# A change to a kernel

A Trainium2 kernel in Tile. Each change is traced through the code before it is run; then its result is given, and at the end why.

## The inputs

From the reference program:

~~~python
D_MODEL = 1024
BATCH = 1
SEQ = 1024
DEPTH = 1
FOX_HEADS = 8
FOX_HEAD_DIM = 64
FOX_WIDTH = FOX_HEADS * FOX_HEAD_DIM
Q_BLOCK = 128
GLA_HEADS = 4
GLA_KEY_DIM = 64
GLA_VAL_DIM = 128
GLA_K_WIDTH = GLA_HEADS * GLA_KEY_DIM
GLA_V_WIDTH = GLA_HEADS * GLA_VAL_DIM
GLA_GATE_RANK = 16
GLA_TAU = 16.0
GLA_CHUNK = 64
POOL_WINDOWS = (2, 4, 8, 16)
POOL_GROUPS = len(POOL_WINDOWS)
POOL_GROUP_DIM = 128
POOL_WIDTH = POOL_GROUPS * POOL_GROUP_DIM
N_BRANCHES = 3
RMS_EPS = 1e-6
IN_SPLITS = (FOX_WIDTH, FOX_WIDTH, FOX_WIDTH, FOX_HEADS,
             GLA_K_WIDTH, GLA_K_WIDTH, GLA_V_WIDTH, GLA_GATE_RANK,
             POOL_WIDTH,
             FOX_WIDTH, GLA_V_WIDTH, POOL_WIDTH,
             N_BRANCHES * D_MODEL)
IN_WIDTH = sum(IN_SPLITS)
kernel_name = 'hybrid_fox_gla_pool_gated_block'
_drawn_inputs = setup_inputs
def setup_inputs(seed: int = 0) -> dict:
    key = jax.random.key(seed)
    ks = jax.random.split(key, 18)
    f32 = jnp.float32
    def nrm(k, shape, std):
        return jax.random.normal(k, shape, f32) * std
    return {
        'x': nrm(ks[0], (BATCH, SEQ, D_MODEL), 1.0),
        'c': nrm(ks[1], (BATCH, D_MODEL), 1.0),
        'w_ada': nrm(ks[2], (DEPTH, D_MODEL, 3 * D_MODEL), 0.5 * D_MODEL ** -0.5),
        'b_ada': nrm(ks[3], (DEPTH, 3 * D_MODEL), 0.01),
        'g_pre': 1.0 + nrm(ks[4], (DEPTH, D_MODEL), 0.1),
        'g_post': 1.0 + nrm(ks[5], (DEPTH, D_MODEL), 0.1),
        'w_in': nrm(ks[6], (DEPTH, D_MODEL, IN_WIDTH), D_MODEL ** -0.5),
        'b_forget': 2.0 + nrm(ks[7], (DEPTH, FOX_HEADS), 0.5),
        'w_gla_gate': nrm(ks[8], (DEPTH, GLA_GATE_RANK, GLA_K_WIDTH), GLA_GATE_RANK ** -0.5),
        'b_gla_gate': nrm(ks[9], (DEPTH, GLA_K_WIDTH), 0.1),
        'g_gla_norm': 1.0 + nrm(ks[10], (DEPTH, GLA_V_WIDTH), 0.1),
        'w_pool': nrm(ks[11], (DEPTH, POOL_GROUPS, POOL_GROUP_DIM, POOL_GROUP_DIM), POOL_GROUP_DIM ** -0.5),
        'pool_scale': 1.0 + nrm(ks[12], (DEPTH, POOL_WIDTH), 0.1),
        'w_br_fox': nrm(ks[13], (DEPTH, FOX_WIDTH, D_MODEL), FOX_WIDTH ** -0.5),
        'w_br_gla': nrm(ks[14], (DEPTH, GLA_V_WIDTH, D_MODEL), GLA_V_WIDTH ** -0.5),
        'w_br_pool': nrm(ks[15], (DEPTH, POOL_WIDTH, D_MODEL), POOL_WIDTH ** -0.5),
        'w_out': nrm(ks[16], (DEPTH, D_MODEL, D_MODEL), D_MODEL ** -0.5),
    }
def setup_inputs(seed=0):
    import zlib
    import numpy as np
    out = dict(_drawn_inputs(seed))
    spreads = {}
    factors = {'b_ada': 4.411, 'b_gla_gate': 5.77, 'g_gla_norm': 2.82, 'pool_scale': 3.156}
    for name, (base, spread) in spreads.items():
        noise = np.random.default_rng([zlib.crc32(name.encode()), seed]).standard_normal(out[name].shape)
        drawn = base * np.exp(spread * noise) if base else spread * noise
        out[name] = jnp.asarray(drawn.astype(out[name].dtype))
    for name, factor in factors.items():
        out[name] = (out[name] * factor).astype(out[name].dtype)
    return out
~~~

## The kernel

This version passes the check below. Parts that the changes do not touch are left out, as marked.

~~~python
from contextlib import ExitStack
import concourse.bass as bass
import concourse.tile as tile
from concourse import bass_utils, mybir
from concourse.masks import make_identity
from concourse._compat import with_exitstack
F32 = mybir.dt.float32
F32R = mybir.dt.float32r
U32 = mybir.dt.uint32
AF = mybir.ActivationFunctionType
ALU = mybir.AluOpType
AX = mybir.AxisListType
PSUM = bass.MemoryType.PSUM
P = 128
S = 1024
D = 1024
HALF = 512
NK = D // P
EPS = 1e-6
C_FQ, C_FK, C_FV, C_FF = 0, 512, 1024, 1536
C_GQ, C_GK, C_GV, C_LR = 1544, 1800, 2056, 2568
C_PU, C_ZF, C_ZG, C_ZP, C_M = 2584, 3096, 3608, 4120, 4632
@with_exitstack
def kernel_body(
# ... lines 25 to 27 left out
    c: bass.AP,
    w_ada: bass.AP,
    b_ada: bass.AP,
    g_pre: bass.AP,
# ... lines 32 to 44 left out
):
    nc = tc.nc
    V, A, G, T = nc.vector, nc.scalar, nc.gpsimd, nc.tensor
    def pool(name, bufs=1, side="left", space=None):
        kw = dict(name=name, bufs=bufs, reuse_waits="tile")
        if space is not None:
            kw["space"] = space
        else:
            kw["side"] = side
        return tc.tile_pool(**kw)
    def open_pool(name, **kw):
        stack = ExitStack()
        return stack.enter_context(pool(name, **kw)), stack
    def after(later, earlier):
        tc.add_manual_dep(later.ins, earlier.ins.name,
                          mybir.DependencyInfo(mybir.DependencyClass.NoSync, mybir.DependencyReason.DATA),
                          reason="issue order")
    def halves():
        return ((0, slice(0, HALF)), (1, slice(HALF, S)))
    cst = ctx.enter_context(pool("cst"))
    wp, wp_stack = open_pool("wp")
    ps_acc = ctx.enter_context(pool("ps_acc", bufs=2, space=PSUM))
    BANKS = {"a": 2, "b": 1, "c": 2, "d": 1}
    def bank(tag, name, shape=(P, HALF)):
        if tag == "acc":
            return ps_acc.tile(list(shape), F32, tag="acc", name=name, bufs=2)
        return ps_acc.tile(list(shape), F32, tag=tag, name=name, bufs=BANKS[tag])
    dram = ctx.enter_context(tc.tile_pool(name="dram", bufs=1, space=bass.MemoryType.DRAM))
    def spill(name, n):
        return [dram.tile([P, S], F32, tag=f"{name}{j}", name=f"{name}{j}") for j in range(n)]
# ... lines 75 to 80 left out
    fc_dram = dram.tile([8, S], F32, tag="fc_d", name="fc_d")
    v_dram = [dram.tile([S, 256], F32, tag=f"v_d{b}", name=f"v_d{b}") for b in range(2)]
    hp, hp_stack = open_pool("hp")
    def const(shape, name, dt=F32):
        return cst.tile(shape, dt, tag=name, name=name)
    def split(raw, hi, lo, scale=1.0, E=None):
        i = A.activation(hi, raw, AF.Copy, scale=scale)
        if scale == 1.0:
            j = (E or V).tensor_tensor(out=lo, in0=raw, in1=hi.bitcast(F32), op=ALU.subtract)
        else:
            j = V.scalar_tensor_tensor(
                out=lo, in0=raw, scalar=scale, in1=hi.bitcast(F32), op0=ALU.mult, op1=ALU.subtract
            )
        return i, j
    def wtile(tag, name, dt=F32R, shape=(P, NK, P)):
        return wp.tile(list(shape), dt, tag=tag, name=name, bufs=1 if tag == "wr" else 3)
    def load_w(src, name):
        raw = wtile("wr", f"wr_{name}", F32)
        nc.sync.dma_start(raw, src.rearrange("(k p) e -> p k e", p=P))
        hi, lo = wtile("wh", f"wh_{name}"), wtile("wl", f"wl_{name}")
        split(raw, hi, lo)
        return hi, lo
    def load_w_in(col, name):
        return load_w(w_in[0, :, col : col + P], name)
    def load_w_256(src, name):
        parts = []
        for kh in range(2):
            rows = src[kh * 512 : (kh + 1) * 512, :].rearrange("(k p) e -> p k e", p=P)
            raw = wtile("wr", f"wr_{name}{kh}", F32, (P, 4, 256))
            nc.sync.dma_start(raw, rows)
            hi, lo = (wtile(t, f"{t}_{name}{kh}", shape=(P, 4, 256)) for t in ("wh", "wl"))
            split(raw, hi, lo)
            parts.append((hi, lo))
        return parts
    def mm3(ps, wh, wl, rh, rl, first, last):
        T.matmul(ps, wh, rh, start=first, stop=False)
        T.matmul(ps, wh, rl, start=False, stop=False)
        T.matmul(ps, wl, rh, start=False, stop=last)
    hh, hl = [], []
    def proj_T(col, name, evac, tag_pool=None):
        wh, wl = load_w_in(col, name)
        for i, hs in halves():
            ps = ps_acc.tile([P, HALF], F32, tag="acc", name=f"ps_{name}{i}")
            for k in range(NK):
                mm3(ps, wh[:, k, :], wl[:, k, :], hh[k][:, hs], hl[k][:, hs], k == 0, k == NK - 1)
            with tc.high_priority():
                evac(i, hs, ps)
    def proj_N256(col, name, evac):
        parts = load_w_256(w_in[0, :, col : col + 256], name)
        for st in range(S // P):
            sl = slice(st * P, (st + 1) * P)
            ps = ps_acc.tile([P, 256], F32, tag="acc", name=f"ps_{name}{st}")
            for k in range(NK):
                wh, wl = parts[k // 4]
                wh, wl = wh[:, k % 4, :], wl[:, k % 4, :]
                T.matmul(ps, hh[k][:, sl], wh, start=(k == 0), stop=False)
                T.matmul(ps, hh[k][:, sl], wl, start=False, stop=False)
                T.matmul(ps, hl[k][:, sl], wh, start=False, stop=(k == NK - 1))
            with tc.high_priority():
                evac(st, ps)
    shr, shr_stack = open_pool("shr", side="right")
    XT = ["x0", "x1", "x2", "x3", "x4", "x5"]
    GT = ["g0", "g1", "g2", "g3"]
    def sh(tag, name, shape=(P, S), dt=F32):
        return shr.tile(list(shape), dt, tag=tag, name=name, bufs=3 if tag == "t" else 1)
    for tag in GT + XT + ["t"] * 3:
        sh(tag, f"{tag}_")
    gq, gk, cum = [None] * 2, [None] * 2, [None] * 2
    gla_c, gla_c_stack = open_pool("gla_c", side="right")
    gmask = gla_c.tile([P, 6, 64], F32, tag="gmask", name="gmask")
    sel4 = gla_c.tile([P, 4, P], F32R, tag="sel4", name="sel4")
    wg_sb = gla_c.tile([16, 256], F32, tag="wg_sb", name="wg_sb")
    ident = const([P, P], "ident")
    make_identity(nc, ident)
    c32 = const([P, 1], "c32")
    G.memset(c32, 1.0 / 32.0)
    one_col = const([P, 1], "one_col")
    V.memset(one_col, 1.0)
    colv = const([P, 64], "colv")
    b_f = const([64, 1], "b_f")
    V.memset(b_f, 0.0)
    sc = const([P, NK], "sc")
    modc = const([P, 3, NK], "modc")
    LV = [16, 8, 4, 2]
    G.memset(gmask, 1.0)
# ... lines 166 to 168 left out
        G.affine_select(out=m, in_=m, pattern=[[-2 * b, n], [0, b]], base=0, channel_multiplier=1,
                        compare_op=ALU.is_ge, fill=0.0)
        G.affine_select(out=m, in_=m, pattern=[[2 * b, n], [0, b]], base=b - 1, channel_multiplier=-1,
                        compare_op=ALU.is_ge, fill=0.0)
    for li, top in ((4, 1), (5, 0)):
        m = gmask[:, li, :]
        G.affine_select(out=m, in_=m, pattern=[[-2, 64]], base=0, channel_multiplier=1,
                        compare_op=ALU.is_ge, fill=0.0)
        G.affine_select(out=m, in_=m, pattern=[[2, 64]], base=top, channel_multiplier=-1,
                        compare_op=ALU.is_ge, fill=0.0)
    for h in range(4):
        V.tensor_copy(sel4[:, h, :], ident[:, 32 * h : 32 * h + 1].to_broadcast([P, P]))
    st_pool, st_stack = open_pool("start", side="right")
    vec = st_pool.tile([32, P], F32, tag="vec", name="vec")
    vec2 = st_pool.tile([10, P], F32, tag="vec2", name="vec2")
    def rows(eng, tile_, dst, n, src):
        eng.dma_start(tile_[dst : dst + n, :], src.rearrange("o (t p) -> (o t) p", p=P))
    rows(nc.scalar, vec, 0, 8, c)
    rows(nc.scalar, vec, 8, 16, b_ada[:, 0 : 2 * D])
    rows(nc.scalar, vec, 24, 8, g_pre)
    wa = []
    def load_wa(kt):
        parts = []
        for z in range(2):
            col = z * D + kt * P
            t = sh((GT + ["t"] * 3)[(2 * kt + z) % 7], f"wa{kt}{z}", (P, NK, P))
            nc.sync.dma_start(t, w_ada[0, :, col : col + P].rearrange("(k p) e -> p k e", p=P))
            parts.append(t)
        wa.append(parts)
    xn = [st_pool.tile([P, D], F32, tag=f"xn{st}", name=f"xn{st}") for st in range(8)]
    def load_x(st):
        nc.sync.dma_start(xn[st], x[0, st * P : (st + 1) * P, :])
    for st in range(4):
        load_x(st)
    load_wa(0)
    for st in range(4, 8):
        load_x(st)
    xT = [hp.tile([P, S], F32, tag=(f"hl{k + 1}" if k < 7 else "hh7"), name=f"xT{k}") for k in range(NK)]
    ss = st_pool.tile([P, 8], F32, tag="ss", name="ss")
    def norm_x(hf):
        hs = slice(hf * HALF, (hf + 1) * HALF)
        sl = slice(4 * hf, 4 * hf + 4)
        for st in range(4 * hf, 4 * hf + 4):
            junk = hp.tile([P, D], F32, tag=f"hh{5 + st % 2}", name=f"junk{st}")
            if st % 2 == 0:
                A.activation(junk, xn[st], AF.Square, accum_out=ss[:, st : st + 1])
            else:
                V.tensor_tensor_reduce(out=junk, in0=xn[st], in1=xn[st], scale=1.0, scalar=0.0,
                                       op0=ALU.mult, op1=ALU.add, accum_out=ss[:, st : st + 1])
        V.tensor_scalar(out=ss[:, sl], in0=ss[:, sl], scalar1=1.0 / D, scalar2=EPS, op0=ALU.mult, op1=ALU.add)
        A.activation(ss[:, sl], ss[:, sl], AF.Sqrt)
        V.reciprocal(ss[:, sl], ss[:, sl])
        pR = bank("da"[hf], f"pR{hf}", (P, 4, P))
        for j in range(4):
            T.matmul(pR[:, j, :], ss[:, 4 * hf + j : 4 * hf + j + 1].to_broadcast([P, P]), ident, start=True, stop=True)
        A.copy(rT[:, hs], pR.rearrange("p a b -> p (a b)"))
    def transpose_x(hf, k0, k1):
        hs = slice(hf * HALF, (hf + 1) * HALF)
        for kt in range(k0, k1):
            px = bank((("a", "a", "c", "c"), ("c", "c", "acc", "acc"))[hf][kt % 4], f"px{kt}{hf}")
            for j in range(4):
                T.transpose(px[:, j * P : (j + 1) * P], xn[4 * hf + j][:, kt * P : (kt + 1) * P], ident)
            if kt % 2 == 0:
                A.copy(xT[kt][:, hs], px)
            else:
                V.tensor_copy(xT[kt][:, hs], px)
    def start_w(col, name, tags):
        raw = wtile(("wh", "wl")[name == "gk0"], f"wr_{name}", F32)
        nc.sync.dma_start(raw, w_in[0, :, col : col + P].rearrange("(k p) e -> p k e", p=P))
        hi = sh(tags[0], f"wh_{name}", (P, NK, P), F32R)
        lo = sh(tags[1], f"wl_{name}", (P, NK, P), F32R)
        return raw, hi, lo
    def split_w(w, k0, k1):
        raw, hi, lo = w
        split(raw[:, k0:k1, :], hi[:, k0:k1, :], lo[:, k0:k1, :])
    def modulation(kt):
        if kt > 0 and kt + 2 < NK:
            load_wa(kt + 2)
        pr = bank("b", f"pr{kt}", (P, 2, P))
        for z in range(2):
            for k in range(NK):
                j = k % 4
                T.matmul(pr[32 * j : 32 * j + 32, z, :], sc[:, k : k + 1].to_broadcast([P, 32]), wa[kt][z][:, k, :],
                         start=(k < 4), stop=(k >= 4))
        ar = st_pool.tile([P, 2, P], F32, tag="ar", name=f"ar{kt}", bufs=2)
        A.copy(ar, pr)
        pt = bank("d", f"pt{kt}", (P, 2, P))
        for j in range(2):
            T.transpose(pt[:, j, :], ar[:, j, :], ident)
        mc = st_pool.tile([P, 2], F32, tag="mc", name=f"mc{kt}", bufs=2)
        V.tensor_reduce(mc, pt.rearrange("p a (g r) -> p a g r", r=32)[:, :, :, 0], axis=AX.X, op=ALU.add)
        V.tensor_tensor(out=modc[:, 0, kt : kt + 1], in0=mc[:, 0:1], in1=bsh[:, kt : kt + 1], op=ALU.add)
        V.tensor_tensor(out=mc[:, 1:2], in0=mc[:, 1:2], in1=bsc[:, kt : kt + 1], op=ALU.add)
        V.scalar_tensor_tensor(out=modc[:, 1, kt : kt + 1], in0=mc[:, 1:2], scalar=1.0,
                               in1=gpre[:, kt : kt + 1], op0=ALU.add, op1=ALU.mult)
    def modulate(kt):
        hh.append(hp.tile([P, S], F32R, tag=f"hh{kt}", name=f"hh{kt}"))
        hl.append(hp.tile([P, S], F32R, tag=f"hl{kt}", name=f"hl{kt}"))
        for hf, hs in halves():
            E = V if kt < 2 else G
            E.tensor_tensor(out=xT[kt][:, hs], in0=xT[kt][:, hs], in1=rT[:, hs], op=ALU.mult)
            ht = st_pool.tile([P, HALF], F32, tag="ht", name=f"ht{kt}{hf}", bufs=3)
            V.tensor_scalar(out=ht, in0=xT[kt][:, hs], scalar1=modc[:, 1, kt : kt + 1],
                            scalar2=modc[:, 0, kt : kt + 1], op0=ALU.mult, op1=ALU.add)
            split(ht, hh[kt][:, hs], hl[kt][:, hs])
    transpose_x(0, 0, NK)
    rT = st_pool.tile([P, S], F32, tag="xn0", name="rT")
    pc = bank("d", "pc", (P, 32))
    T.transpose(pc, vec, ident[0:32, 0:32])
    V.tensor_copy(colv[:, 0:32], pc)
    cv, bsh, bsc, gpre = colv[:, 0:8], colv[:, 8:16], colv[:, 16:24], colv[:, 24:32]
    th8 = st_pool.tile([P, 8], F32, tag="th8", name="th8")
    A.activation(th8, cv, AF.Tanh, scale=0.5)
    sc8 = st_pool.tile([P, 8], F32, tag="sc8", name="sc8")
    V.scalar_tensor_tensor(out=sc8, in0=th8, scalar=1.0, in1=cv, op0=ALU.add, op1=ALU.mult)
    V.tensor_scalar(out=sc, in0=sc8, scalar1=0.5, scalar2=None, op0=ALU.mult)
    norm_x(0)
    modulation(0)
    norm_x(1)
    transpose_x(1, 0, 2)
    wn = st_pool.tile([P, NK, 64], F32, tag="wn", name="wn")
    V.memset(wn, 0.0)
    nc.sync.dma_start(wn[:, :, 0:16], w_in[0, :, C_LR : C_LR + 16].rearrange("(k p) e -> p k e", p=P))
    nc.sync.dma_start(wn[:, :, 32:40], w_in[0, :, C_FF : C_FF + 8].rearrange("(k p) e -> p k e", p=P))
    wnr = st_pool.tile([P, NK, P], F32R, tag="wnr", name="wnr")
    split(wn[:, 0:2, :], wnr[:, 0:2, 0:64], wnr[:, 0:2, 64:128])
    wq = start_w(C_GQ, "gq0", ("x3", "x4"))
    wk = start_w(C_GK, "gk0", ("x5", "x2"))
    nc.sync.dma_start(b_f[32:40, :], b_forget.rearrange("o e -> e o"))
    rows(nc.sync, vec2, 0, 4, g_gla_norm)
    rows(nc.sync, vec2, 4, 4, pool_scale)
    rows(nc.sync, vec2, 8, 2, b_gla_gate)
    nc.sync.dma_start(wg_sb, w_gla_gate[0])
    load_wa(1)
    load_wa(2)
    modulate(0)
    split_w(wq, 0, 2)
    split_w(wk, 0, 2)
    transpose_x(1, 2, 4)
    modulation(1)
    ps_q = [bank("acc", f"ps_gq0{i}") for i in range(2)]
    ps_n = [bank("a", f"ps_n{i}") for i in range(2)]
    ps_k = [bank("c", f"ps_gk0{i}") for i in range(2)]
    pc2 = bank("d", "pc2", (P, 10))
    T.transpose(pc2, vec2, ident[0:10, 0:10])
    V.tensor_copy(colv[:, 32:42], pc2)
    ggn, psc, bgate = colv[:, 32:36], colv[:, 36:40], colv[:, 40:42]
    def first_products(kt):
        f, l = kt == 0, kt == NK - 1
        for i, hs in halves():
            if f:
                T.matmul(ps_n[i], wnr[:, kt, :], hh[kt][:, hs], start=True, stop=False)
            T.matmul(ps_n[i][0:64, :], wnr[:, kt, 0:64], hl[kt][:, hs], start=False, stop=False)
            if not f:
                T.matmul(ps_n[i], wnr[:, kt, :], hh[kt][:, hs], start=False, stop=l)
        for (_, wh, wl), pss in ((wq, ps_q), (wk, ps_k)):
            for i, hs in halves():
                mm3(pss[i], wh[:, kt, :], wl[:, kt, :], hh[kt][:, hs], hl[kt][:, hs], f, l)
    transpose_x(1, 4, NK)
    for kt in range(NK):
        if kt == 0:
            modulate(1)
            split(wn[:, 2:NK, :], wnr[:, 2:NK, 0:64], wnr[:, 2:NK, 64:128])
        if kt % 2 == 0 and kt + 2 < NK:
            split_w(wq, kt + 2, kt + 4)
            split_w(wk, kt + 2, kt + 4)
        if kt + 2 < NK:
            modulation(kt + 2)
        if 0 < kt < NK - 1:
            modulate(kt + 1)
        first_products(kt)
    SCL = 0.125
    def evac_q(p):
        return lambda i, hs, ps: A.activation(gq[p][:, hs], ps, AF.Copy, scale=SCL)
    def evac_k(p):
        return lambda i, hs, ps: A.copy(gk[p][:, hs], ps)
    for p in range(2):
        gq[p], gk[p], cum[p] = (sh(XT[3 * p + n], f"{nm}{p}") for n, nm in enumerate(("gq", "gk", "cum")))
    lrf = sh("t", "lrf", (64, S))
    lrT = lrf[0:16, :]
    ffx = lrf
    for i, hs in halves():
        evac_q(0)(i, hs, ps_q[i])
        evac_k(0)(i, hs, ps_k[i])
        nt = st_pool.tile([64, HALF], F32, tag="nt", name=f"nt{i}", bufs=2)
        A.copy(nt, ps_n[i][64:128, :])
        V.tensor_tensor(out=lrT[:, hs], in0=ps_n[i][0:16, :], in1=nt[0:16, :], op=ALU.add)
        V.scalar_tensor_tensor(out=ffx[32:40, hs], in0=ps_n[i][32:40, :], scalar=b_f[32:40, :], in1=nt[32:40, :],
                               op0=ALU.add, op1=ALU.add)
    def log_sigmoid(xt, n, name, tag):
        w = xt.shape[-1]
        e = sh(tag[0], f"{name}e", (P, w))[n, :]
        a = sh(tag[1], f"{name}a", (P, w))[n, :]
        l = sh(tag[2], f"{name}l", (P, w))[n, :]
        V.scalar_tensor_tensor(out=e, in0=xt, scalar=-1.0, in1=xt, op0=ALU.mult, op1=ALU.min)
        A.activation(e, e, AF.Exp)
        A.activation(l, e, AF.Ln, bias=1.0)
        V.tensor_scalar(out=a, in0=e, scalar1=1.0, scalar2=-1.0, op0=ALU.add, op1=ALU.add)
        V.tensor_tensor(out=a, in0=a, in1=e, op=ALU.subtract)
        V.scalar_tensor_tensor(out=l, in0=xt, scalar=0.0, in1=l, op0=ALU.min, op1=ALU.subtract)
        V.tensor_tensor(out=l, in0=l, in1=a, op=ALU.add)
        return l
    st_stack.close()
    ogla = [None] * 4
    gt_, gt_stack = open_pool("gla_tail", side="right")
    gp, gp_stack = open_pool("gla", side="right")
    def forget_logs():
        r8 = slice(32, 40)
        lf = log_sigmoid(ffx[r8, :], r8, "lf", GT[0:3])
        fcum = sh(GT[3], "fcum", (64, S))
        V.tensor_tensor_scan(out=fcum[r8, :], data0=one_col[r8, :].to_broadcast([8, S]), data1=lf, initial=0.0,
                             op0=ALU.mult, op1=ALU.add)
        nc.sync.dma_start(fc_dram, fcum[r8, :])
    vg = [[None] * 8 for _ in range(2)]
    def evac_vg(b):
        def f(st, ps):
            t = gp.tile([P, 256], F32, tag="vg", name=f"vg{b}{st}", bufs=10)
            A.copy(t, ps)
            vg[b][st] = t
        return f
    def evac_vf(b):
        def f(st, ps):
            t = gp.tile([P, 256], F32, tag="vf", name=f"vf{b}{st}", bufs=3)
            A.copy(t, ps)
            nc.sync.dma_start(v_dram[b][st * P : (st + 1) * P, :], t)
        return f
    msq = [gt_.tile([P, HALF], F32, tag=f"msq{p}", name=f"msq{p}") for p in range(2)]
    def gates(p):
        xt = sh(GT[3], f"lx{p}")
        for i, hs in halves():
            ps = bank("b", f"psl{p}{i}")
            T.matmul(ps, wg_sb[:, p * P : (p + 1) * P], lrT[:, hs], start=True, stop=True)
            A.activation(xt[:, hs], ps, AF.Identity, bias=bgate[:, p : p + 1])
        l = log_sigmoid(xt, slice(0, P), f"gl{p}", GT[0:3])
        V.tensor_scalar(out=l, in0=l, scalar1=1.0 / 16.0, scalar2=None, op0=ALU.mult)
        for cc in range(8):
            cs = slice(cc * P, (cc + 1) * P)
            V.tensor_tensor_scan(out=cum[p][:, cs], data0=one_col.to_broadcast([P, P]), data1=l[:, cs], initial=0.0,
                                 op0=ALU.mult, op1=ALU.add)
    qbd = []
    for i in range(3):
        t = gp.tile([P, 4, 2, 64], F32, tag=f"qbd{i}", name=f"qbd{i}")
        G.memset(t, 0.0)
        qbd.append(t)
    scs = []
    for i in range(2):
        t = gp.tile([P, 4, P], F32, tag=f"scs{i}", name=f"scs{i}")
        G.memset(t, 0.0)
        scs.append(t)
    qrot = [0]
    srot = [0]
    state = [None, None]
    def level_ops(p, hs, b, uid):
        n = HALF // (2 * b)
        cv4 = cum[p][:, hs].rearrange("p (n t b) -> p n t b", t=2, b=b)
        q4 = gq[p][:, hs].rearrange("p (n t b) -> p n t b", t=2, b=b)
        ref = cv4[:, :, 0, b - 1 : b].to_broadcast([P, n, b])
        e = gp.tile([P, n, 2, b], F32, tag="e", name=f"e{uid}", bufs=2)
        G.tensor_tensor(out=e[:, :, 0, :], in0=ref, in1=cv4[:, :, 0, :], op=ALU.subtract)
        G.tensor_tensor(out=e[:, :, 1, :], in0=cv4[:, :, 1, :], in1=ref, op=ALU.subtract)
        A.activation(e, e, AF.Exp)
        kt_ = gp.tile([P, HALF], F32, tag="kt_", name=f"kt{uid}", bufs=2)
        V.tensor_tensor(out=kt_, in0=gk[p][:, hs], in1=e.rearrange("p n t b -> p (n t b)"), op=ALU.mult)
        qb = next_qbd()
        for h in range(2):
            r = slice(64 * h, 64 * h + 64)
            if b <= 64:
                nb = 64 // b
# ... lines 437 to 443 left out
    def next_qbd():
        t = qbd[qrot[0] % 3]
        qrot[0] += 1
        return t
    def last_ops(p, hs, uid):
# ... lines 449 to 451 left out
        e = gp.tile([P, HALF // 2], F32, tag="e", name=f"eo{uid}", bufs=2)
        V.tensor_tensor(out=e, in0=cv2[:, :, 1], in1=cv2[:, :, 0], op=ALU.subtract)
        A.activation(e, e, AF.Exp)
        kt_ = gp.tile([P, HALF // 2, 2], F32, tag="kt_", name=f"ko{uid}", bufs=2)
        V.tensor_tensor(out=kt_[:, :, 0], in0=k2[:, :, 0], in1=e, op=ALU.mult)
        A.copy(kt_[:, :, 1], k2[:, :, 1])
        res = []
        for par in (1, 0):
            qb = next_qbd()
            for h in range(2):
                r = slice(64 * h, 64 * h + 64)
                V.tensor_copy(qb[r, :, h, :], q2[r, :, par].rearrange("p (c n) -> p c n", n=64))
            res.append(qb)
        return kt_.rearrange("p n t -> p (n t)"), res[0], gk[p][:, hs], res[1]
    mark = []
    def gla_unit(p, hf):
        hs = slice(hf * HALF, (hf + 1) * HALF)
        uid = f"{p}{hf}"
        cum3 = cum[p][:, hs].rearrange("p (c t) -> p c t", t=P)
        ec = gp.tile([P, HALF], F32, tag="e", name=f"ec{uid}", bufs=2)
        A.activation(ec, cum[p][:, hs], AF.Exp)
        qe = gp.tile([P, HALF], F32, tag="qe", name=f"qe{uid}", bufs=2)
        V.tensor_tensor(out=qe, in0=gq[p][:, hs], in1=ec, op=ALU.mult)
        el = gp.tile([P, 4], F32, tag="el", name=f"el{uid}", bufs=2)
        V.tensor_copy(el, ec.rearrange("p (c t) -> p c t", t=P)[:, :, P - 1])
        ek = gp.tile([P, HALF], F32, tag="e", name=f"ek{uid}", bufs=2)
        V.tensor_tensor(out=ek.rearrange("p (c t) -> p c t", t=P),
                        in0=cum3[:, :, P - 1 : P].to_broadcast([P, 4, P]), in1=cum3, op=ALU.subtract)
        A.activation(ek, ek, AF.Exp)
        kh = gp.tile([P, HALF], F32, tag="kh", name=f"kh{uid}")
        V.tensor_tensor(out=kh, in0=gk[p][:, hs], in1=ek, op=ALU.mult)
        sc = [scs[0], scs[1]]
        def put(cp, lv, mi, ps):
            dst = sc[cp]
            if lv == 64:
                A.copy(dst[0:64, :, 64:128], ps[0:64])
            elif lv == 32:
                A.copy(dst[0:32, :, 32:64], ps[0:32, :, 0:32])
                A.copy(dst[64:96, :, 96:128], ps[64:96, :, 32:64])
            elif lv >= 2:
                n = 64 // lv
                d = dst.rearrange("p c (n t b) -> p c n t b", t=2, b=lv)[:, :, :, 1, :]
                m = gmask[:, mi, :].rearrange("p (n b) -> p n b", b=lv).unsqueeze(1).to_broadcast([P, 4, n, lv])
                V.copy_predicated(d, m.bitcast(U32), ps.rearrange("p c (n b) -> p c n b", b=lv))
            else:
                d = dst.rearrange("p c (n t) -> p c n t", t=2)[:, :, :, 1 if lv == 1 else 0]
                m = gmask[:, mi, :].unsqueeze(1).to_broadcast([P, 4, 64])
                V.copy_predicated(d, m.bitcast(U32), ps)
        def emit(lv_list):
            for cp in range(2):
                pl = bank("a", f"psc{uid}{lv_list[0][0]}{cp}", (P, 4, len(lv_list), 64))
                for li, (lv, mi, kt_, qb) in enumerate(lv_list):
                    for c2 in range(2):
                        cc = cp * 2 + c2
                        T.matmul(pl[:, 2 * c2 : 2 * c2 + 2, li, :], kt_[:, cc * P : (cc + 1) * P], qb[:, cc],
                                 start=True, stop=True)
                for li, (lv, mi, kt_, qb) in enumerate(lv_list):
                    put(cp, lv, mi, pl[:, :, li, :])
        lvls = [64, 32, 16, 8, 4, 2]
        mis = [None, None, 0, 1, 2, 3]
        for a in range(0, 6, 2):
            lst = []
            for j in (a, a + 1):
                kt_, qb = level_ops(p, hs, lvls[j], f"{uid}_{lvls[j]}")
                lst.append((lvls[j], mis[j], kt_, qb))
            emit(lst)
        k1, q1, k0, q0 = last_ops(p, hs, uid)
        emit([(1, 4, k1, q1), (0, 5, k0, q0)])
        ops_ = [bank("c", f"pso{uid}{h}") for h in range(2)]
        for cc in range(4):
            ch = hf * 4 + cc
            ts_ = slice(cc * P, (cc + 1) * P)
            vt = vg[p][ch]
            for h in range(2):
                T.matmul(ops_[h][:, ts_], vt[:, h * P : (h + 1) * P], sc[cc // 2][:, (cc % 2) * 2 + h, :],
                         start=True, stop=(ch == 0))
            for h in range(2):
                if ch > 0:
                    r = slice(64 * h, 64 * h + 64)
                    T.matmul(ops_[h][:, ts_], state[p][r, :], qe[r, ts_], start=False, stop=True)
            if ch < 7:
                pk = bank("b", f"pk{uid}{cc}", (P, P))
                T.transpose(pk, kh[:, ts_], ident)
                kn = gp.tile([P, P], F32, tag="kn", name=f"kn{uid}{cc}", bufs=2)
                A.copy(kn, pk)
                pd = bank("d", f"pd{uid}{cc}", (P, P))
                for h in range(2):
                    T.matmul(pd[64 * h : 64 * h + 64, :], kn[:, 64 * h : 64 * h + 64], vt[:, h * P : (h + 1) * P],
                             start=True, stop=True)
                sn = gp.tile([P, P], F32, tag="S", name=f"S{uid}{cc}", bufs=3)
                if ch == 0:
                    V.tensor_copy(sn, pd)
                else:
                    i = V.scalar_tensor_tensor(out=sn, in0=state[p], scalar=el[:, cc : cc + 1], in1=pd,
                                           op0=ALU.mult, op1=ALU.add)
                state[p] = sn
                if (p, hf, cc) == (0, 0, 2):
                    mark.append(i)
        pm = bank("d", f"pm{uid}")
        o2s = []
        for h in range(2):
            hd = 2 * p + h
            if hf == 0:
                ogla[hd] = gt_.tile([P, S], F32, tag="ogla", name=f"ogla{hd}", bufs=2)
            A.activation(ogla[hd][:, hs], ops_[h], AF.Copy, scale=ggn[:, hd : hd + 1])
            o2 = gp.tile([P, HALF], F32, tag="o2", name=f"o2{uid}{h}", bufs=2)
            A.activation(o2, ops_[h], AF.Square)
            o2s.append(o2)
        for h in range(2):
            r = 32 * (2 * hf + h)
            T.matmul(pm[r : r + 32, :], c32.to_broadcast([P, 32]), o2s[h], start=True, stop=True)
        r = slice(64 * hf, 64 * hf + 64)
        V.tensor_scalar(out=msq[p][r, :], in0=pm[r, :], scalar1=32.0 / P, scalar2=EPS, op0=ALU.mult, op1=ALU.add)
    last = []
    def rms_gla(p):
        A.activation(msq[p], msq[p], AF.Sqrt)
        last.append(V.reciprocal(msq[p], msq[p]))
        rr = sh(GT[0], f"rr{p}", dt=F32R)
        rh, rl = rr[:, 0:HALF], rr[:, HALF:S]
        split(msq[p], rh, rl)
        for h in range(2):
            hd = 2 * p + h
            for hf, hs in halves():
                pb = bank("c", f"pb{hd}{hf}")
                T.matmul(pb, sel4[:, 2 * hf + h, :], rh, start=True, stop=False)
# ... lines 577 to 597 left out
    NH = NK // 2
    LO, HI = slice(0, HALF), slice(HALF, S)
# ... lines 600 to 602 left out
    TQ = {"T2": tq, "T3": tq, "T4": tr}
    for nm in ("T3", "T2", "T4"):
        for k in range(NH):
            for part in "hl":
                TQ[nm].tile([P, HALF], F32R, tag=f"{nm}{part}{k}", name=f"{nm}{part}{k}_")
    def small(tag, name, bufs=2, dt=F32):
        bufs = SB.get(tag, bufs)
        return sp.tile([P, HALF], dt, tag=tag, name=name, bufs=bufs)
    T1, T2, T3, T4 = [], [], [], []
    wrot = [0]
    def wt(name, dt=F32R):
        wrot[0] += 1
        return sh((["t"] * 3 + XT)[(wrot[0] - 1) % 9], name, dt=dt)
    def h_combos():
        late = []
        for k in range(NH):
# ... lines 619 to 628 left out
            for lst, src, nm in ((T2, b22, "T2"), (T3, b12, "T3"), (T4, b21, "T4")):
                hi = TQ[nm].tile([P, HALF], F32R, tag=f"{nm}h{k}", name=f"{nm}h{k}")
                lo = TQ[nm].tile([P, HALF], F32R, tag=f"{nm}l{k}", name=f"{nm}l{k}")
# ... lines 632 to 634 left out
        for k in range(NH):
            split(late[k], hh[k][:, HI], hl[k][:, HI])
            T1.append((hh[k][:, HI], hl[k][:, HI]))
    def load_seven(col, name):
        raw = []
        for kh in range(2):
            t = wtile(("wr", "wh")[kh], f"wr_{name}{kh}", F32, (P, NH, 256))
# ... lines 642 to 646 left out
        def st(n, in0, in1, op):
            t = tmp[(n - 1) // 2][:, (LO, HI)[(n - 1) % 2]].rearrange("p (k e) -> p k e", k=NH)
            G.tensor_tensor(out=t, in0=in0, in1=in1, op=op)
            return t
# ... lines 651 to 662 left out
    SB = {"p1": 1}
    def seven(col, name, dst, post):
        ws = load_seven(col, name)
        o = [dst(0), dst(1)]
        def prod(n, rhs):
            ps = bank(("acc", "a", "c", "a", "c", "b", "d")[n], f"pp{n}_{name}")
            hi, lo = ws[n]
            for k in range(NH):
                rh, rl = rhs(k)
                mm3(ps, hi[:, k, :], lo[:, k, :], rh, rl, k == 0, k == NH - 1)
            return ps
        def plus(E, dst, a, b):
            with tc.high_priority():
                E.tensor_tensor(out=dst, in0=a, in1=b, op=ALU.add)
        def out_(E, j, i, a, b):
            hs = (LO, HI)[i]
            plus(E, o[j][:, hs], a, b)
            post(j, i, hs)
# ... lines 681 to 703 left out
        out_(V, 1, 0, ps, u2)
    def plain(col, name, dst, post):
        for j in range(2):
            o = dst(j)
            def ev(i, hs, ps):
                A.copy(o[:, hs], ps)
                post(j, i, hs)
            proj_T(col + j * P, f"{name}{j}", ev)
    def pair(col, name, f, fin, fn=None):
        o, done = {}, {}
        def dst(j):
            o[j] = big(f"o{j}_{name}") if f is plain else small_out(j, name)
            return o[j]
        def post(j, i, hs):
            if fn is not None:
                with tc.high_priority():
                    fn(o[j][:, hs], f"{name}{j}{i}")
            done[j] = done.get(j, 0) + 1
            if done[j] == 2:
                fin(j, o[j])
# ... lines 724 to 726 left out
    def to_dram(tiles):
        return lambda j, t: stores.append(nc.sync.dma_start(tiles[j], t))
    brot = [0]
    def big(name, dt=F32):
        brot[0] += 1
        return sh(GT[brot[0] % 2], name, dt=dt)
    def parts_to_dram(t, hi_d, lo_d, name, scale=1.0, hi=None):
        if hi is None:
            hi = big(f"hi_{name}", F32R)
        split(t, hi, t.bitcast(F32R), scale)
        nc.sync.dma_start(hi_d, hi.bitcast(F32))
        nc.sync.dma_start(lo_d, t)
    def fin_qk(q, hd_, ld_, scale, name):
        return lambda j, t: parts_to_dram(t, hd_[2 * q + j], ld_[2 * q + j], f"{name}{q}{j}", scale)
    def og_parts(h):
        g, t = big(f"og_in{h}"), big(f"szg{h}")
        nc.sync.dma_start(g, og_dram[h])
        nc.sync.dma_start(t, szg_dram[h])
        G.tensor_tensor(out=t, in0=t, in1=g, op=ALU.mult)
        parts_to_dram(t, ogh_dram[h], ogl_dram[h], f"og{h}", hi=g.bitcast(F32R))
    def small_out(j, name):
        return wtile(("wh", "wl")[j], f"o{j}_{name}", F32, (P, S))
    def silu2(t, name):
        th = small("v", f"th{name}")
        A.activation(th, t, AF.Tanh, scale=0.5)
        V.scalar_tensor_tensor(out=t, in0=th, scalar=1.0, in1=t, op0=ALU.add, op1=ALU.mult)
    def tanh_m(t, name):
        A.activation(t, t, AF.Tanh, scale=0.5)
# ... lines 755 to 759 left out
        cur, sh = u, 1
# ... lines 761 to 766 left out
        V.tensor_tensor(out=cur[:, 0 : w - 1], in0=cur[:, 0 : w - 1], in1=rc[:, 0 : w - 1], op=ALU.mult)
        V.tensor_tensor(out=u[:, 0 : w - 1], in0=cur[:, 0 : w - 1], in1=u[:, 0 : w - 1], op=ALU.subtract)
        V.scalar_tensor_tensor(out=u[:, w - 1 : S], in0=cur[:, w - 1 : S], scalar=1.0 / w, in1=u[:, w - 1 : S],
                               op0=ALU.mult, op1=ALU.subtract)
    def fin_pool(q, d):
        def f(j, t):
            g = 2 * q + j
            raw = sp.tile([P, P], F32, tag="wpr", name=f"wpr{g}")
            nc.sync.dma_start(raw, w_pool[0, g])
            wph = sp.tile([P, P], F32R, tag="wph", name=f"wph{g}")
            wpl = sp.tile([P, P], F32R, tag="wpl", name=f"wpl{g}")
# ... lines 778 to 805 left out
    def load_kl(p, h):
        r3 = (2 * p + h) % 3
        t = sh(GT[0], f"kl{p}{h}", dt=F32R) if r3 == 0 else fq_.tile([P, S], F32R, tag=f"kl{r3}", name=f"kl{p}{h}")
        for rows_ in (slice(0, 64), slice(64, 128)):
            nc.sync.dma_start(t[rows_, :].bitcast(F32), fkl_dram[p][64 * h : 64 * h + 64, :])
        kl[p, h] = t
# ... lines 812 to 828 left out
    def chunks(W):
        if W <= HALF:
            return [(0, W)]
        return [(0, HALF), (HALF, W)]
    ahead = {}
    def scores(p, h, i):
        uid = f"{p}{h}{i}"
        W = (i + 1) * P
        q_t = hq[p, h][:, i * P : (i + 1) * P]
        fd = cst.tile([P, P], F32, tag="Fd", name=f"Fd{uid}", bufs=2)
        G.affine_select(out=fd, in_=Fb[p, h][:, i * P : W], pattern=[[-1, P]], base=0,
                        channel_multiplier=1, compare_op=ALU.is_ge, fill=1e30)
        if trot[0] % 6 < 3:
            t = sh("t", f"t{uid}")
        else:
            t = fp.tile([P, S], F32, tag="t2", name=f"t{uid}", bufs=3)
        trot[0] += 1
        mx = cst.tile([P, 4], F32, tag="mx", name=f"mx{uid}", bufs=3)
# ... lines 847 to 864 left out
        ng = cst.tile([P, 1], F32, tag="ng", name=f"ng{uid}", bufs=3)
        V.tensor_reduce(ng, mx[:, 0:nm], axis=AX.X, op=ALU.max, negate=True)
        sm = cst.tile([P, 1], F32, tag="sm", name=f"sm{uid}", bufs=3)
        A.activation(t[:, :W], t[:, :W], AF.Exp, bias=ng[:, 0:1], accum_out=sm)
        V.reciprocal(sm, sm)
        V.tensor_scalar(out=t[:, :W], in0=t[:, :W], scalar1=sm[:, 0:1], scalar2=None, op0=ALU.mult)
        return t
    def start_ahead():
        load_kl(0, 0)
        load_qk(0)
        for i in (7, 6):
            ahead[0, 0, i] = scores(0, 0, i)
# ... lines 877 to 891 left out
    def load_y(src, name):
        raw = yp.tile([P, NK, P], F32, tag="wr", name=f"wr_{name}", bufs=2)
        nc.sync.dma_start(raw[:, 0:4, :], src.rearrange("(k p) e -> p k e", p=P))
        hi = yp.tile([P, 4, P], F32R, tag="wh", name=f"wh_{name}", bufs=2)
        lo = yp.tile([P, 4, P], F32R, tag="wl", name=f"wl_{name}", bufs=2)
        split(raw[:, 0:4, :], hi, lo, 0.25)
        return hi, lo
# ... lines 899 to 901 left out
    def load_v(b):
        for kh in (1, 0):
            t = fq_.tile([P, 4, 256], F32, tag="vf", name=f"vf{b}{kh}", bufs=3)
            nc.sync.dma_start(t, v_dram[b][kh * HALF : (kh + 1) * HALF, :].rearrange("(k p) e -> p k e", p=P))
            vf[b, kh] = t
    def attention(p):
        ofox[p] = fp.tile([P, S], F32, tag="ofox", name=f"ofox{p}", bufs=2)
        for g in range(3, -1, -1):
            nkb = 2 * g + 2
            pts = {}
            for h in range(2):
                for kg in range((nkb + 3) // 4):
                    pts[h, kg] = fp.tile([P, 4, 256], F32, tag="PT", name=f"PT{p}{g}{h}{kg}", bufs=4)
# ... lines 915 to 936 left out
        z = yp.tile([P, S], F32, tag="z", name=f"szf{p}")
# ... lines 938 to 941 left out
        G.tensor_tensor(out=z, in0=o, in1=z, op=ALU.mult)
# ... lines 943 to 946 left out
        G.tensor_tensor(out=z.bitcast(F32R), in0=z, in1=o, op=ALU.subtract)
        nc.sync.dma_start(ofh_dram[p], o)
        nc.sync.dma_start(ofl_dram[p], z)
    def ld(name, src):
        t = yp.tile([P, S], F32, tag="ld", name=name, bufs=2)
        if src is not None:
            nc.sync.dma_start(t, src)
        return t
# ... lines 955 to 959 left out
    def og_tiles(b, k):
        pl = oga if b else ogf
        oh = pl.tile([P, S], F32R, tag="ogh", name=f"ogh{b}{k}", bufs=4)
        ol = pl.tile([P, S], F32R, tag="ogl", name=f"ogl{b}{k}", bufs=4)
        og[b][k] = (oh, ol)
        return oh, ol
    def og_load(b, k):
        oh, ol = og_tiles(b, k)
        nc.sync.dma_start(oh.bitcast(F32), og_hi[b][k])
        return nc.sync.dma_start(ol.bitcast(F32), og_lo[b][k])
    pre = {}
    def y_tile(b, j, mode, banks=("acc", "acc")):
        wbr = (w_br_fox, w_br_gla, w_br_pool)[b]
        wh, wl = pre.pop((b, j)) if (b, j) in pre else load_y(wbr[0, :, j * P : (j + 1) * P], f"y{b}{j}")
        t = ld(f"m_in{b}{j}", m_dram[b * 8 + j])
        if mode == "first":
            merged[j] = mA.tile([P, S], F32, tag="mA", name=f"mrg{j}", bufs=8)
        if mode == "last":
            mh[j] = mA.tile([P, S], F32R, tag="mA", name=f"mh{j}", bufs=8)
            ml[j] = mB.tile([P, S], F32R, tag="mB", name=f"ml{j}", bufs=8)
        for i, hs in halves():
# ... lines 981 to 989 left out
            else:
                E = G if j < 7 else V
                E.tensor_tensor(out=t[:, hs], in0=t[:, hs], in1=merged[j][:, hs], op=ALU.add)
                split(t[:, hs], mh[j][:, hs], ml[j][:, hs])
    gb = yp.tile([P, D], F32, tag="gb", name="gb")
    stores.append(nc.sync.dma_start(gb, b_ada[0:1, 2 * D : 3 * D].to_broadcast([P, D])))
    def gate_part(q):
        raw = yp.tile([P, NK, P], F32, tag="wr", name=f"wrg{q}", bufs=2)
        nc.sync.dma_start(raw, w_ada[0, :, 2 * D + q * P : 2 * D + (q + 1) * P].rearrange("(k p) e -> p k e", p=P))
        ps = ps_acc.tile([P, HALF], F32, tag="acc", name=f"psg{q}")
# ... lines 1000 to 1002 left out
        gr = yp.tile([P, P], F32, tag="gr", name=f"gr{q}", bufs=2)
        A.copy(gr, ps[:, 0:P])
        pg = ps_acc.tile([P, HALF], F32, tag="acc", name=f"pg{q}")
        T.matmul(pg[:, 0:P], c32.to_broadcast([P, P]), gr, start=True, stop=True)
        qs = slice(q * P, (q + 1) * P)
        V.tensor_tensor(out=gb[:, qs], in0=pg[:, 0:P], in1=gb[:, qs], op=ALU.add)
# ... lines 1009 to 1027 left out
    KEEP = 3
# ... lines 1029 to 1043 left out
    def load_wo(k2, n):
        raw = yp.tile([P, 2, HALF], F32, tag="wr", name=f"wro{k2}{n}", bufs=2)
        nc.sync.dma_start(raw, w_out[0, k2 * 256 : (k2 + 1) * 256, n * HALF : (n + 1) * HALF].rearrange(
            "(k p) e -> p k e", p=P))
        hi = wo.tile([P, 2, HALF], F32R, tag=f"woh{k2}{n}", name=f"woh{k2}{n}")
        lo = wo.tile([P, 2, HALF], F32R, tag=f"wol{k2}{n}", name=f"wol{k2}{n}")
        split(raw, hi, lo)
        woh.append(hi)
        wol.append(lo)
# ... lines 1053 to 1057 left out
    V.tensor_tensor(out=gb, in0=gb, in1=gpo, op=ALU.mult)
    for st in range(8):
        sl = slice(st * P, (st + 1) * P)
        xr = ld(f"xr{st}", x[0, sl, :])
        y = ogf.tile([P, D], F32, tag="ogh", name=f"yo{st}", bufs=4)
        jk = ogf.tile([P, D], F32, tag="ogl", name=f"jk{st}", bufs=4)
        s2 = yp.tile([P, 4], F32, tag="s2", name=f"s2{st}", bufs=2)
# ... lines 1065 to 1076 left out
        r = yp.tile([P, 1], F32, tag="r", name=f"r{st}", bufs=2)
        V.tensor_reduce(r, s2[:, 0 : len(cuts) - 1], axis=AX.X, op=ALU.add)
        V.tensor_scalar(out=r, in0=r, scalar1=1.0 / D, scalar2=EPS, op0=ALU.mult, op1=ALU.add)
# ... lines 1080 to 1091 left out
_INS = ['x', 'c', 'w_ada', 'b_ada', 'g_pre', 'g_post', 'w_in', 'b_forget', 'w_gla_gate', 'b_gla_gate',
        'g_gla_norm', 'w_pool', 'pool_scale', 'w_br_fox', 'w_br_gla', 'w_br_pool', 'w_out']
_OUTS = [((1, 1024, 1024), 'float32')]
def kernel(**inputs):
# ... lines 1096 to 1102 left out
    for name in _INS:
        a = _np.ascontiguousarray(inputs[name])
        arrays[f"in_{name}_dram"] = a
        args.append(nc.dram_tensor(f"in_{name}_dram", a.shape, _mybir.dt.from_np(a.dtype), kind="ExternalInput").ap())
    for i, (shape, dtype) in enumerate(_OUTS):
        dt = _mybir.dt.from_np(_np.dtype(dtype))
        args.append(nc.dram_tensor(f"out_{i}_dram", shape, dt, kind="ExternalOutput").ap())
# ... lines 1110 to 1115 left out
~~~

## The check

Each version is built for the chip and then run in the instruction-level simulator with its race detector on. The run must end, and the outputs must be finite and agree with the reference within bounds. A version can fail by a data race, a semaphore race, a deadlock, NaN or inf, wrong values, a read of memory that it has not written, or a refusal by the build. The simulator fills memory that was never written with NaN and refuses most reads of bytes that still belong to an earlier tile. Tile gives a tile its slot at its first write; tiles of one tag take their slots in the order in which the code first writes them, while other ready work may be reordered; a deadlock over slots is found when the kernel is built.

## Change 1, to the kernel above

~~~diff
--- before.py
+++ after.py
@@ -187,28 +187,27 @@
     rows(nc.scalar, vec, 8, 16, b_ada[:, 0 : 2 * D])
     rows(nc.scalar, vec, 24, 8, g_pre)
     wa = []
-    def load_wa(kt):
-        parts = []
-        for z in range(2):
-            col = z * D + kt * P
-            t = sh((GT + ["t"] * 3)[(2 * kt + z) % 7], f"wa{kt}{z}", (P, NK, P))
-            nc.sync.dma_start(t, w_ada[0, :, col : col + P].rearrange("(k p) e -> p k e", p=P))
-            parts.append(t)
+    ring = [0]
+    def load_wa(j):
+        parts = {}
+        for kh in range(2):
+            for z in range(2):
+                t = sh((GT + ["t"] * 3 + XT[0:2])[ring[0] % 9], f"wa{j}{z}{kh}", (P, 4, 256))
+                ring[0] += 1
+                col = z * D + j * 256
+                nc.sync.dma_start(t, w_ada[0, kh * 512 : (kh + 1) * 512, col : col + 256].rearrange(
+                    "(k p) e -> p k e", p=P))
+                parts[z, kh] = t
         wa.append(parts)
     xn = [st_pool.tile([P, D], F32, tag=f"xn{st}", name=f"xn{st}") for st in range(8)]
-    def load_x(st):
+    for st in range(8):
         nc.sync.dma_start(xn[st], x[0, st * P : (st + 1) * P, :])
-    for st in range(4):
-        load_x(st)
     load_wa(0)
-    for st in range(4, 8):
-        load_x(st)
     xT = [hp.tile([P, S], F32, tag=(f"hl{k + 1}" if k < 7 else "hh7"), name=f"xT{k}") for k in range(NK)]
     ss = st_pool.tile([P, 8], F32, tag="ss", name="ss")
-    def norm_x(hf):
-        hs = slice(hf * HALF, (hf + 1) * HALF)
-        sl = slice(4 * hf, 4 * hf + 4)
-        for st in range(4 * hf, 4 * hf + 4):
+    def norm_x(g):
+        sl = slice(2 * g, 2 * g + 2)
+        for st in (2 * g, 2 * g + 1):
             junk = hp.tile([P, D], F32, tag=f"hh{5 + st % 2}", name=f"junk{st}")
             if st % 2 == 0:
                 A.activation(junk, xn[st], AF.Square, accum_out=ss[:, st : st + 1])
@@ -218,10 +217,9 @@
         V.tensor_scalar(out=ss[:, sl], in0=ss[:, sl], scalar1=1.0 / D, scalar2=EPS, op0=ALU.mult, op1=ALU.add)
         A.activation(ss[:, sl], ss[:, sl], AF.Sqrt)
         V.reciprocal(ss[:, sl], ss[:, sl])
-        pR = bank("da"[hf], f"pR{hf}", (P, 4, P))
-        for j in range(4):
-            T.matmul(pR[:, j, :], ss[:, 4 * hf + j : 4 * hf + j + 1].to_broadcast([P, P]), ident, start=True, stop=True)
-        A.copy(rT[:, hs], pR.rearrange("p a b -> p (a b)"))
+        a, b = 2 * g, 2 * g + 1
+        A.activation(xn[a], xn[a], AF.Copy, scale=ss[:, a : a + 1])
+        V.tensor_scalar(out=xn[b], in0=xn[b], scalar1=ss[:, b : b + 1], scalar2=None, op0=ALU.mult)
     def transpose_x(hf, k0, k1):
         hs = slice(hf * HALF, (hf + 1) * HALF)
         for kt in range(k0, k1):
@@ -241,38 +239,30 @@
     def split_w(w, k0, k1):
         raw, hi, lo = w
         split(raw[:, k0:k1, :], hi[:, k0:k1, :], lo[:, k0:k1, :])
-    def modulation(kt):
-        if kt > 0 and kt + 2 < NK:
-            load_wa(kt + 2)
-        pr = bank("b", f"pr{kt}", (P, 2, P))
-        for z in range(2):
-            for k in range(NK):
-                j = k % 4
-                T.matmul(pr[32 * j : 32 * j + 32, z, :], sc[:, k : k + 1].to_broadcast([P, 32]), wa[kt][z][:, k, :],
-                         start=(k < 4), stop=(k >= 4))
-        ar = st_pool.tile([P, 2, P], F32, tag="ar", name=f"ar{kt}", bufs=2)
-        A.copy(ar, pr)
-        pt = bank("d", f"pt{kt}", (P, 2, P))
-        for j in range(2):
-            T.transpose(pt[:, j, :], ar[:, j, :], ident)
-        mc = st_pool.tile([P, 2], F32, tag="mc", name=f"mc{kt}", bufs=2)
-        V.tensor_reduce(mc, pt.rearrange("p a (g r) -> p a g r", r=32)[:, :, :, 0], axis=AX.X, op=ALU.add)
-        V.tensor_tensor(out=modc[:, 0, kt : kt + 1], in0=mc[:, 0:1], in1=bsh[:, kt : kt + 1], op=ALU.add)
-        V.tensor_tensor(out=mc[:, 1:2], in0=mc[:, 1:2], in1=bsc[:, kt : kt + 1], op=ALU.add)
-        V.scalar_tensor_tensor(out=modc[:, 1, kt : kt + 1], in0=mc[:, 1:2], scalar=1.0,
-                               in1=gpre[:, kt : kt + 1], op0=ALU.add, op1=ALU.mult)
+    def modulation(j):
+        pr = bank("b", f"pr{j}", (P, 2, 256))
+        for kh in range(2):
+            for z in range(2):
+                for k in range(4):
+                    T.matmul(pr[32 * k : 32 * k + 32, z, :], sc[:, 4 * kh + k : 4 * kh + k + 1].to_broadcast([P, 32]),
+                             wa[j][z, kh][:, k, :], start=(kh == 0), stop=(kh == 1))
+        ar = st_pool.tile([P, 4, P], F32, tag="ar", name=f"ar{j}", bufs=2)
+        A.copy(ar, pr.rearrange("p z (c e) -> p (z c) e", e=P))
+        pt = bank("d", f"pt{j}", (P, 4))
+        for i in range(4):
+            T.matmul(pt[:, i : i + 1], ar[:, i, :], c32, start=True, stop=True)
+        js = slice(2 * j, 2 * j + 2)
+        mc = st_pool.tile([P, 2], F32, tag="mc", name=f"mc{j}", bufs=2)
+        V.tensor_tensor(out=modc[:, 0, js], in0=pt[:, 0:2], in1=bsh[:, js], op=ALU.add)
+        V.tensor_tensor(out=mc, in0=pt[:, 2:4], in1=bsc[:, js], op=ALU.add)
+        V.tensor_tensor(out=modc[:, 1, js], in0=mc, in1=gpre[:, js], op=ALU.mult)
     def modulate(kt):
         hh.append(hp.tile([P, S], F32R, tag=f"hh{kt}", name=f"hh{kt}"))
         hl.append(hp.tile([P, S], F32R, tag=f"hl{kt}", name=f"hl{kt}"))
         for hf, hs in halves():
-            E = V if kt < 2 else G
-            E.tensor_tensor(out=xT[kt][:, hs], in0=xT[kt][:, hs], in1=rT[:, hs], op=ALU.mult)
-            ht = st_pool.tile([P, HALF], F32, tag="ht", name=f"ht{kt}{hf}", bufs=3)
-            V.tensor_scalar(out=ht, in0=xT[kt][:, hs], scalar1=modc[:, 1, kt : kt + 1],
+            V.tensor_scalar(out=xT[kt][:, hs], in0=xT[kt][:, hs], scalar1=modc[:, 1, kt : kt + 1],
                             scalar2=modc[:, 0, kt : kt + 1], op0=ALU.mult, op1=ALU.add)
-            split(ht, hh[kt][:, hs], hl[kt][:, hs])
-    transpose_x(0, 0, NK)
-    rT = st_pool.tile([P, S], F32, tag="xn0", name="rT")
+            split(xT[kt][:, hs], hh[kt][:, hs], hl[kt][:, hs])
     pc = bank("d", "pc", (P, 32))
     T.transpose(pc, vec, ident[0:32, 0:32])
     V.tensor_copy(colv[:, 0:32], pc)
@@ -282,9 +272,13 @@
     sc8 = st_pool.tile([P, 8], F32, tag="sc8", name="sc8")
     V.scalar_tensor_tensor(out=sc8, in0=th8, scalar=1.0, in1=cv, op0=ALU.add, op1=ALU.mult)
     V.tensor_scalar(out=sc, in0=sc8, scalar1=0.5, scalar2=None, op0=ALU.mult)
-    norm_x(0)
+    V.tensor_scalar(out=bsc, in0=bsc, scalar1=1.0, scalar2=None, op0=ALU.add)
+    for g in range(2):
+        norm_x(g)
+    transpose_x(0, 0, NK)
+    for g in range(2, 4):
+        norm_x(g)
     modulation(0)
-    norm_x(1)
     transpose_x(1, 0, 2)
     wn = st_pool.tile([P, NK, 64], F32, tag="wn", name="wn")
     V.memset(wn, 0.0)
@@ -299,13 +293,12 @@
     rows(nc.sync, vec2, 4, 4, pool_scale)
     rows(nc.sync, vec2, 8, 2, b_gla_gate)
     nc.sync.dma_start(wg_sb, w_gla_gate[0])
-    load_wa(1)
-    load_wa(2)
+    for j in range(1, 4):
+        load_wa(j)
     modulate(0)
     split_w(wq, 0, 2)
     split_w(wk, 0, 2)
-    transpose_x(1, 2, 4)
-    modulation(1)
+    transpose_x(1, 2, NK)
     ps_q = [bank("acc", f"ps_gq0{i}") for i in range(2)]
     ps_n = [bank("a", f"ps_n{i}") for i in range(2)]
     ps_k = [bank("c", f"ps_gk0{i}") for i in range(2)]
@@ -316,25 +309,19 @@
     def first_products(kt):
         f, l = kt == 0, kt == NK - 1
         for i, hs in halves():
-            if f:
-                T.matmul(ps_n[i], wnr[:, kt, :], hh[kt][:, hs], start=True, stop=False)
-            T.matmul(ps_n[i][0:64, :], wnr[:, kt, 0:64], hl[kt][:, hs], start=False, stop=False)
-            if not f:
-                T.matmul(ps_n[i], wnr[:, kt, :], hh[kt][:, hs], start=False, stop=l)
+            T.matmul(ps_n[i], wnr[:, kt, :], hh[kt][:, hs], start=f, stop=False)
+            T.matmul(ps_n[i], wnr[:, kt, :], hl[kt][:, hs], start=False, stop=l)
         for (_, wh, wl), pss in ((wq, ps_q), (wk, ps_k)):
             for i, hs in halves():
                 mm3(pss[i], wh[:, kt, :], wl[:, kt, :], hh[kt][:, hs], hl[kt][:, hs], f, l)
-    transpose_x(1, 4, NK)
     for kt in range(NK):
         if kt == 0:
-            modulate(1)
             split(wn[:, 2:NK, :], wnr[:, 2:NK, 0:64], wnr[:, 2:NK, 64:128])
         if kt % 2 == 0 and kt + 2 < NK:
             split_w(wq, kt + 2, kt + 4)
             split_w(wk, kt + 2, kt + 4)
-        if kt + 2 < NK:
-            modulation(kt + 2)
-        if 0 < kt < NK - 1:
+            modulation(kt // 2 + 1)
+        if kt + 1 < NK:
             modulate(kt + 1)
         first_products(kt)
     SCL = 0.125
~~~

### Trace

1. The hunks, in order.
 - `load_wa(j)`: four `(P, 4, 256)` tiles per call, keyed `[z, kh]`, from a nine-entry ring over g0..g3, t, t, t, x0, x1.
 - `xn` loads: all eight precede `load_wa(0)`.
 - `norm_x(g)`: works on pairs and scales `xn` in place; `pR` and `rT` are removed.
 - `modulation(j)`: 256 columns per z, `pr` (P,2,256) in bank tag "b", `kh` outside `z`; a matmul with `c32` into `pt` (P,4) in bank "d" replaces transpose and reduce.
 - `modulate`: `ht` is removed; `xT[kt]` is scaled in place and split from there.
 - `bsc` gains 1 in place. `norm_x`, `transpose_x`, `load_wa`, `modulation` and `modulate` calls are reordered.
 - `first_products`: the `hl` product spans all 128 output rows.

2. The ring. Each tile holds 4·256·4 = 4096 bytes, equal to the default `(P, S)` tile. Call 0 takes g0,g1,g2,g3; call 1 takes t,t,t,x0; call 2 takes x1,g0,g1,g2; call 3 takes g3,t,t,t. Does x0 or x1 collide with the early weights? `start_w` uses x3,x4 and x5,x2, so no. Reuse of g0..g3 awaits `modulation(0)`, coded earlier. Reuse of t awaits `modulation(1)`, at kt=0. Could a sync DMA parked there block what `modulation(1)` needs? Its weights, `vec2`, `wg_sb`, `wq` and `wk` are all issued before `load_wa(3)`, so nothing upstream is blocked.

3. `norm_x(g)`. `A.activation(xn[a], xn[a], AF.Copy, scale=ss[:, a : a + 1])` has a [128,1] scale in SBUF, a form that the Trainium skill allows for ACTIVATE, and full elementwise overlap. `ss` columns 2g and 2g+1 are written by the two accumulations and then passed through sqrt and reciprocal. Do the transposes read scaled data? `transpose_x(0, ...)` uses `xn[0..3]`, scaled by g=0,1; `transpose_x(1, ...)` uses `xn[4..7]`, scaled by g=2,3 and coded before it. The printed readers of `rT` go with it.

4. Index arithmetic. In the loop, kt=0,2,4 call `modulation(1)`, `(2)`, `(3)`; at kt=6 `kt + 2 < NK` is false. `modulate(1)` runs at kt=0 using columns 0:2 from j=0; `modulate(2)` at kt=1 uses j=1; `modulate(7)` at kt=6 uses j=3. All `modc` columns are written first. `bsc` plus one stands in for the former `scalar=1.0` add.

5. `pt`. `ar` is (P,4,P) with chunk order z0c0, z0c1, z1c0, z1c1. Each column of `pt` sums 128 rows times 1/32; the 32-row replication cancels and the four group partials add. `pt[:, 0:2]` is the shift and `pt[:, 2:4]` the scale. The four single-column outputs with `start=True` never accumulate, so a later cleared bit costs nothing. Each VectorE add has one PSUM input.

6. `pr` accumulation. The matmuls use `start=(kh == 0), stop=(kh == 1)` with `kh` outermost. Do the two z groups in one quadrant overlap? `pr` is 2·256·4 = 2048 bytes, one bank. For quadrant k=0 (partitions 0..31) the order is:
 - kh=0, z=0, start: columns 0:256 written, their bits set.
 - kh=0, z=1, start: the whole bank's bits in that quadrant are cleared, then columns 256:512 are set.
 - kh=1, z=0, no start: bits for 0:256 are clear, so it overwrites.
 - kh=1, z=1, no start: bits set, so it adds.
The Trainium skill's PSUM page says that a second `first_mm` in the same bank and quadrant makes the first group's next matmul overwrite its partial sum. The removed code ran all eight k of z=0 before z=1 opened. On a chip, k tiles 0..3 of the shift are then lost in every quadrant and every j: half the contraction for `modc[:, 0, :]`, finite but wrong.

7. `first_products`. With `hl` across all columns, rows 64:128 gain a low-times-low term, later added through `nt`. Both halves of `wnr` are written by the two `split` calls. Start occurs once per `ps_n` bank, at kt=0, and stop at kt=7 on the second matmul. This closes.

8. `modulate` and the hp slots. `hp` is opened with `bufs=1`, and `xT` has `tag=(f"hl{k + 1}" if k < 7 else "hh7")`. Can the split read `xT[kt]` while writing `hh[kt]` and `hl[kt]`?
 - kt=0: reads slot hl1, writes hh0 and hl0. Distinct.
 - kt=3: reads hl4, writes hh3 and hl3; hl3 was `xT[2]`, last read by `modulate(2)`. It closes.
 - kt=5 and 6: hh5 and hh6 held `junk` tiles, finished in `norm_x`; hl5 and hl6 were `xT[4]` and `xT[5]`.
 - kt=7: `xT[7]` occupies hh7, and `hh[7]` has tag hh7, the same single slot.

9. Following kt=7. `split(xT[kt][:, hs], hh[kt][:, hs], hl[kt][:, hs])` issues `A.activation(hi, raw, AF.Copy, ...)` with `raw` in `xT[7]` and `hi` in `hh[7]`. That activation is the first write of `hh[7]`, so it needs the slot, which is freed only after every access of `xT[7]`. Those accesses include this activation's own read, the VectorE subtract that reads `raw` along with `hi`, and the half-1 `tensor_scalar` and split. The instruction waits on its own completion.
 Could reordering rescue it? Half 1's split has the same read-and-write pair, and the subtract needs `hi`. No order works. Formerly `ht` broke the cycle: both halves of `ht` (3 buffers) could be made from `xT[7]`, releasing hh7 before any `hh[7]` write.

10. Weighing. Two faults stand. The z interleave in `pr` would give wrong values on a chip. The hh7 cycle exists on every schedule and is met when slots are assigned, during the build, before any value is computed. No operand that the hardware rules would refuse was found in the added instructions, and the lines left out do not touch `modulate` or the `xT` tags. The forecast is a deadlock over the slot of tag hh7, with the clobbered shift sum behind it.

Verdict before the run: it deadlocks (chance of passing: 2 in 100).

### Result

The version deadlocked.

~~~text
DeadlockException: Deadlock detected!
Tile hh7_718 (needed by I-721, InstActivation from kernel.py::87) is waiting for a slot of tag 'hh7' (without tag= or offset=, a tile's tag is its name) of pool 'hp' (bufs=1); all of that tag's slots are held by xT7_240.
Tile wr_fv00_1578 (needed by I-1579, InstDMACopy from kernel.py::110) is waiting for a slot of tag 'wr' of pool 'wp' (bufs=1); all of that tag's slots are held by wr_gk1_1299.
Tile wh_gk1_1301 (needed by I-1303, InstActivation from kernel.py::87) is waiting for a slot of tag 'wh' of pool 'wp' (bufs=3); all of that tag's slots are held by wh_gq1_1243, wh_gv00_824, wh_gv01_830.
Tile ps_gv00_834 (needed by I-835, InstMatmult from kernel.py::136) is waiting for a slot of tag 'acc' of pool 'ps_acc' (bufs=2); all of that tag's slots are held by ps_gq00_467, ps_gq01_468.
If the tiles on a line above must be live at the same time, raise bufs= for their tag or give some of them another tag.
  line 1097, in kernel: with _tile.TileContext(nc, schedule_with_timeline_sim=True) as tc:
~~~

## Trying a fix

Steps 8 and 9 found it: hh7_718, needed by I-721 in the split at line 87, waits for xT7_240, which I-721 itself reads. The message's other waits likely follow. A staging tile frees `xT[7]`; the `z` order mends step 6's separate fault.

~~~diff
--- before.py
+++ after.py
@@ -242,6 +242,6 @@
     def modulation(j):
         pr = bank("b", f"pr{j}", (P, 2, 256))
-        for kh in range(2):
-            for z in range(2):
+        for z in range(2):
+            for kh in range(2):
                 for k in range(4):
                     T.matmul(pr[32 * k : 32 * k + 32, z, :], sc[:, 4 * kh + k : 4 * kh + k + 1].to_broadcast([P, 32]),
@@ -260,8 +260,9 @@
         hh.append(hp.tile([P, S], F32R, tag=f"hh{kt}", name=f"hh{kt}"))
         hl.append(hp.tile([P, S], F32R, tag=f"hl{kt}", name=f"hl{kt}"))
+        ht = xT[kt] if kt < NK - 1 else st_pool.tile([P, S], F32, tag="xn0", name=f"ht{kt}")
         for hf, hs in halves():
-            V.tensor_scalar(out=xT[kt][:, hs], in0=xT[kt][:, hs], scalar1=modc[:, 1, kt : kt + 1],
+            V.tensor_scalar(out=ht[:, hs], in0=xT[kt][:, hs], scalar1=modc[:, 1, kt : kt + 1],
                             scalar2=modc[:, 0, kt : kt + 1], op0=ALU.mult, op1=ALU.add)
-            split(xT[kt][:, hs], hh[kt][:, hs], hl[kt][:, hs])
+            split(ht[:, hs], hh[kt][:, hs], hl[kt][:, hs])
     pc = bank("d", "pc", (P, 32))
     T.transpose(pc, vec, ident[0:32, 0:32])
~~~

Both kt=7 `tensor_scalar` halves can fill `ht` before any write of `hh[7]`, so `xT[7]` ends without that write. The staging tile takes the slot of `xn[0]`, whose last transposes are coded long before, and adds no space. With `z` outermost each sum in `pr` ends before the next start. The remaining risk is a second slot wait, or a reordering in which half 1 fails to pass half 0's split; the earlier kernel needed the same reordering. Chance of passing: 85 in 100.

The patched version passed the check.

The run confirms that the `hh7` wait is gone and the outputs agree; the patched version was not run on a chip. The patch cures the fault for the check. The two hunks ran together: only the staging hunk touches the tiles of the `hh7` wait, so the finished build bears it out, while no run shows the `z` hunk by itself. At kt=7 the first split waits for both halves of `ht`, as it did before the change, and one in-place use of `xT` is given up. A slot of its own for `xT[7]` was another place to mend, which was not tried.

## Why change 1 failed

By the slot rule settled for Tile, a tile takes its slot at its first write, and the earlier tile holds it until its last access. An instruction that is both that first write and an access of the holder cannot start in any order. Before the change, the separate `ht` tiles let both halves leave `xT[7]` ahead of the split.

On a chip. The build stops while the instructions are being ordered, so no program exists and nothing reaches a chip.

The trace in hindsight. The forecast was right, for the right cause; steps 8 and 9 decided it.

The `pr` interleave of step 6 was never run by itself: the failing version stopped in the build, and the patched version has `for z in range(2):` outside `kh`. That fault rests on the PSUM rule of the Trainium skill. The message lists no wait on the ring's tags, which fits step 2.

Step 10 says that the lines left out do not touch `modulate` or the `xT` tags, which the printed code cannot show. For the deciding tag the message supports it, since it names the holder.

To carry over. When a change removes a staging tile and makes an operation read its source directly, check whether the destination must take the slot that the source still holds, at every loop index including the odd last one. If any instruction must access both tiles, or an access of the source depends on a write of the destination, no order of the code can free the slot.
